# A change to a kernel

A Trainium2 kernel in raw Bass. Each change is traced through the code before it is run; then its result is given, and at the end why.

## The inputs

From the reference program:

~~~python
D_MODEL = 1024
BATCH = 1
SEQ = 4096
DEPTH = 1
DEC_BATCH = 8
DEC_SEQ = 16
PAST_LEN = 1024
CHUNK = 64
PLE_DIM = 256
H_A = 8
DK = 64
DV = 64
W_A = H_A * DV
QKV_A = 2 * H_A * DK + H_A * DV
CONV_W = 4
H_B = 8
D_B = 64
W_B = H_B * D_B
LEFT_CHUNKS = 8
BAND_PAST = LEFT_CHUNKS * CHUNK
MAX_REL = 128
N_REL = 2 * MAX_REL + 1
D_MIX = W_A + W_B
SPLIT_SIZES = (QKV_A, H_A, H_A, W_A, W_B, W_B, W_B, W_B)
D_PROJ = sum(SPLIT_SIZES)
EPS = 1e-6
kernel_name = 'hybrid_gdn_chunkband_streaming_step'
_drawn_inputs = setup_inputs
def setup_inputs(seed: int = 0) -> dict:
    key = jax.random.key(seed)
    ks = jax.random.split(key, 24)
    f32 = jnp.float32
    def nrm(k, shape, s):
        return jax.random.normal(k, shape, f32) * s
    wc = min(BAND_PAST, PAST_LEN)
    dt = jnp.exp(jax.random.uniform(ks[12], (DEPTH, H_A), f32, math.log(1e-3), math.log(1e-1)))
    return {
        'x_prompt': nrm(ks[0], (BATCH, SEQ, D_MODEL), 1.0),
        'x_sample': nrm(ks[1], (DEC_BATCH, DEC_SEQ, D_MODEL), 1.0),
        'state_conv': nrm(ks[2], (DEPTH, DEC_BATCH, CONV_W - 1, QKV_A), 1.0),
        'state_gdn': nrm(ks[3], (DEPTH, DEC_BATCH, H_A, DK, DV), 0.3),
        'cache_k': nrm(ks[4], (DEPTH, DEC_BATCH, wc, H_B, D_B), 1.0),
        'cache_v': nrm(ks[5], (DEPTH, DEC_BATCH, wc, H_B, D_B), 1.0),
        'p_prompt': nrm(ks[6], (DEPTH, BATCH, SEQ, PLE_DIM), 1.0),
        'p_sample': nrm(ks[7], (DEPTH, DEC_BATCH, DEC_SEQ, PLE_DIM), 1.0),
        'ln_g': 1.0 + nrm(ks[8], (DEPTH, D_MODEL), 0.05),
        'w_in': nrm(ks[9], (DEPTH, D_MODEL, D_PROJ), D_MODEL ** -0.5),
        'conv_w': nrm(ks[10], (DEPTH, CONV_W, QKV_A), CONV_W ** -0.5),
        'a_log': jnp.log(jax.random.uniform(ks[11], (DEPTH, H_A), f32, 1.0, 16.0)),
        'dt_bias': dt + jnp.log(-jnp.expm1(-dt)),
        'gdn_norm_g': 1.0 + nrm(ks[13], (DEPTH, DV), 0.05),
        'q_norm_g': 1.0 + nrm(ks[14], (DEPTH, D_B), 0.05),
        'k_norm_g': 1.0 + nrm(ks[15], (DEPTH, D_B), 0.05),
        'rel_bias': nrm(ks[16], (DEPTH, H_B, N_REL), 0.5),
        'w_out': nrm(ks[17], (DEPTH, D_MIX, D_MODEL), D_MIX ** -0.5),
        'w_ple_proj': nrm(ks[18], (DEPTH, PLE_DIM, D_MODEL), PLE_DIM ** -0.5),
        'ple_norm_g': 1.0 + nrm(ks[19], (DEPTH, D_MODEL), 0.05),
        'w_ple_gate': nrm(ks[20], (DEPTH, D_MODEL, D_MODEL), D_MODEL ** -0.5),
    }
def setup_inputs(seed=0):
    import zlib
    import numpy as np
    out = dict(_drawn_inputs(seed))
    spreads = {}
    factors = {'cache_k': 2.782,
     'gdn_norm_g': 3.034,
     'q_norm_g': 8.0,
     'rel_bias': 5.279,
     'ple_norm_g': 3.501}
    for name, (base, spread) in spreads.items():
        noise = np.random.default_rng([zlib.crc32(name.encode()), seed]).standard_normal(out[name].shape)
        drawn = base * np.exp(spread * noise) if base else spread * noise
        out[name] = jnp.asarray(drawn.astype(out[name].dtype))
    for name, factor in factors.items():
        out[name] = (out[name] * factor).astype(out[name].dtype)
    return out
~~~

## The kernel

This version passes the check below. Parts that the changes do not touch are left out, as marked.

~~~python
from contextlib import ExitStack
import concourse.bass as bass
import numpy as np
from concourse import mybir
F32 = mybir.dt.float32
F32R = mybir.dt.float32r
ACT = mybir.ActivationFunctionType
ALU = mybir.AluOpType
AX = mybir.AxisListType
P = 128
EPS = 1e-6
class Phase:
# ... lines 13 to 15 left out
    def sb(self, name, shape, dt=F32):
        return self.stack.enter_context(self.nc.sbuf_tensor(name, shape, dt))
    def ps(self, name, shape, dt=F32):
        return self.stack.enter_context(self.nc.psum_tensor(name, shape, dt))
    def sem(self, name):
        self.sems.append(self.nc.alloc_semaphore(name=name))
        return self.sems[-1]
# ... lines 23 to 25 left out
def waits_apart(eng, met, waits):
    regs = [(sem, value if isinstance(value, int) else eng.to_reg(value)) for sem, value in waits]
    eng.wait_ge(*met)
    for sem, value in regs:
        if not isinstance(value, int) or value > 0:
            eng.wait_ge(sem, value)
# ... lines 32 to 34 left out
def identity(eng, tile, filled):
    eng.memset(tile[:, :], 0.0).then_inc(filled, 1)
    eng.wait_ge(filled, 1)
    eng.affine_select(out=tile[:, :], in_=tile[:, :], compare_op=ALU.not_equal, fill=1.0, base=0,
                      pattern=[[-1, P]], channel_multiplier=1).then_inc(filled, 1)
def matmul3(nc, out, x_hi, x_lo, w_hi, w_lo, first, last):
    nc.tensor.matmul(out, x_hi, w_hi, start=first, stop=False)
    nc.tensor.matmul(out, x_hi, w_lo, start=False, stop=False)
    return nc.tensor.matmul(out, x_lo, w_hi, start=False, stop=last)
def load_weight(sp, k, stages, rows, there, lo_ok):
    if k >= len(stages):
        sp.wait_ge(lo_ok, k - len(stages) + 1)
    sp.dma_start(stages[k % len(stages)], rows).then_inc(there[k], 16)
def weight_hi(e, k, stages, hi, there, hi_ok):
    e.wait_ge(there[k], 16)
    e.activation(hi[k], stages[k % len(stages)], ACT.Copy).then_inc(hi_ok, 1)
def weight_lo(v, k, stages, hi, lo, hi_ok, lo_ok):
    v.wait_ge(hi_ok, k + 1)
    v.tensor_tensor(lo[k], stages[k % len(stages)], hi[k].bitcast(F32), ALU.subtract).then_inc(lo_ok, 1)
def project_a(nc, d, s):
    D, KT, QKV = s.D, s.D // P, s.QKV
    BLOCKS = s.SEQ // (2 * P)
    G = QKV // P
    HA, N, HALO, TAPS = s.HA, 2 * P, s.CONVW - 1, s.CONVW
    WCOLS = QKV + 2 * HA
    with ExitStack() as stack:
        ph = Phase(nc, stack)
        w_hi = ph.sb("a_w_hi", [P, KT, WCOLS], F32R)
# ... lines 63 to 69 stand in the diff
        act = [ph.sb(f"a_act{i}", [P, G, N]) for i in range(2)]
        taps = ph.sb("a_taps", [P, TAPS, G])
        lnT = ph.sb("a_lnT", [P, KT])
        ident = ph.sb("a_ident", [P, P])
        ssq = ph.sb("a_ssq", [P, 2])
        var = ph.sb("a_var", [P, 2])
        rstd = ph.sb("a_rstd", [P, 2])
        neg_half = ph.sb("a_neg_half", [P, 2])
        dt_b = ph.sb("a_dt", [2 * HA, 1])
        alog = ph.sb("a_alog", [2 * HA, 1])
# ... lines 80 to 88 stand in the diff
        consts = ph.sem("a_consts")
        filled = ph.sem("a_filled")
        cleared = ph.sem("a_cleared")
        rated = ph.sem("a_rated")
        w_in = [ph.sem(f"a_w_in{k}") for k in range(KT)]
        w_hi_ok = ph.sem("a_w_hi_ok")
        w_lo_ok = ph.sem("a_w_lo_ok")
        x_in = [ph.sem(f"a_x_in{i}") for i in range(2)]
        ssq_ok = ph.sem("a_ssq_ok")
        var_ok = ph.sem("a_var_ok")
        rstd_ok = ph.sem("a_rstd_ok")
        scaled = ph.sem("a_scaled")
        xT_ps = ph.sem("a_xT_ps")
        full_ok = ph.sem("a_full_ok")
        hi_ok = ph.sem("a_hi_ok")
        lo_ok = ph.sem("a_lo_ok")
# ... lines 105 to 109 left out
        ab_ok = ph.sem("a_ab_ok")
        ab_v = ph.sem("a_ab_v")
        ab_s = ph.sem("a_ab_s")
# ... lines 113 to 118 stand in the diff
        stages = [x[:, 0:WCOLS] for x in flat] + [x[:, WCOLS:2 * WCOLS] for x in flat[0:2]]
        block = stack.enter_context(nc.Block())
        @block.sync
        def _(sp):
            with nc.allow_non_contiguous_dma(reason="small per-channel constants, once"):
                sp.dma_start(lnT[:, :], d.ln_g.rearrange("(k p) -> p k", p=P)).then_inc(consts, 16)
                for j in range(TAPS):
                    sp.dma_start(taps[:, j, :], d.conv_w[j, :].rearrange("(g p) -> p g", p=P)).then_inc(consts, 16)
                sp.wait_ge(cleared, 2)
                sp.dma_start(dt_b[0:HA, :], d.dt_bias.rearrange("(h o) -> h o", o=1)).then_inc(consts, 16)
                sp.dma_start(alog[0:HA, :], d.a_log.rearrange("(h o) -> h o", o=1)).then_inc(consts, 16)
            for a in range(2):
                sp.dma_start(x_raw[a][:, :], d.x_p[a * P:(a + 1) * P, :]).then_inc(x_in[a], 16)
            for k in range(KT):
                load_weight(sp, k, stages, d.w_in[k * P:(k + 1) * P, 0:WCOLS], w_in, w_lo_ok)
            for a in range(2):
                sp.wait_ge(xT_ps, a + 1)
                sp.dma_start(x_raw[a][:, :], d.x_p[N + a * P:N + (a + 1) * P, :]).then_inc(x_in[a], 16)
            def load_ahead(b, src):
# ... lines 138 to 143 stand in the diff
                sp.dma_start(d.betaT[:, bass.ds(b * N, n)], beta[HA:2 * HA, 0:n]).then_inc(ab_stored, 16)
            def store(b, par):
                sp.wait_ge(silu, G * (b + 1))
                sp.dma_start(d.qkvT[:, bass.ds(b * N, N)].rearrange("(g p) t -> p g t", p=P),
                             act[par][:, :, :]).then_inc(stored[par], 16)
                store_ab(b, N)
            with sp.Fori(0, BLOCKS // 2 - 1) as i:
# ... lines 151 to 159 stand in the diff
            store(BLOCKS - 1, 1)
            sp.wait_ge(evac, 4 + G * (BLOCKS + 1))
            sp.dma_start(d.rawT_s.rearrange("(g p) t -> p g t", p=P), raw[0][:, :, HALO:HALO + P]).then_inc(last_rows, 16)
            store_ab(BLOCKS, P)
            for par in range(2):
# ... lines 165 to 170 stand in the diff
            pool.memset(neg_half[:, :], -0.5).then_inc(filled, 1)
            pool.wait_ge(filled, 3)
            def norm(t, a):
                waits_apart(pool, (filled, 3), [(ssq_ok, t + 1)])
                pool.tensor_scalar(var[:, a:a + 1], ssq[:, a:a + 1], 1.0 / D, EPS, ALU.mult, ALU.add).then_inc(var_ok, 1)
                pool.wait_ge(var_ok, t + 1)
                pool.tensor_tensor(rstd[:, a:a + 1], var[:, a:a + 1], neg_half[:, a:a + 1], ALU.pow).then_inc(rstd_ok, 1)
            for a in range(2):
                norm(a, a)
            with pool.Fori(0, BLOCKS) as b:
# ... lines 181 to 183 left out
        def _(e):
            e.sem_inc(evac, 4)
            e.wait_ge(consts, 16 * (TAPS + 3))
            e.activation(rate[:, :], alog[:, :], ACT.Exp).then_inc(rated, 1)
            def square(t, b, a, first=False):
                e.wait_ge(x_in[a], 16 * (b + 1))
                if not first:
                    e.wait_ge(ssq_ok, t)
                e.activation(squares[:, :], x_raw[a][:, :], ACT.Square, accum_out=ssq[:, a:a + 1]).then_inc(ssq_ok, 1)
            def scale(t, a):
                e.wait_ge(rstd_ok, t + 1)
# ... lines 195 to 201 stand in the diff
            scale(1, 1)
            for k in range(KT):
                weight_hi(e, k, stages, parts_hi, w_in, w_hi_ok)
                if k == 3:
                    split_hi(0, 0, 0)
                if k == 5:
                    split_hi(1, 0, 1)
            def run_block(b, par, tail=False):
                def conv_silu(g):
                    e.wait_ge(conv, TAPS * (G * b + g + 1))
                    e.activation(act[par][:, g, :], act[par][:, g, :], ACT.Silu).then_inc(silu, 1)
                for g in range(G):
# ... lines 214 to 217 left out
                    if not tail:
# ... lines 219 to 224 left out
                        if g == 4:
                            split_hi(2 * b + 2, 1 - par, 0)
                        if g == 5:
                            square(2 * b + 3, b + 1, 1)
                        if g == 6:
                            scale(2 * b + 3, 1)
                        if g == 9:
                            split_hi(2 * b + 3, 1 - par, 1)
                if not tail:
                    conv_silu(G - 1)
                    e.wait_ge(evac, 4 + G * (b + 1))
# ... lines 236 to 241 stand in the diff
            with e.Fori(0, BLOCKS // 2) as i:
                for par in range(2):
                    run_block(2 * i + par, par)
            run_block(BLOCKS, 0, tail=True)
        @block.tensor
        def _(pe):
            pe.wait_ge(filled, 2)
            def transposes(t, a):
                pe.wait_ge(scaled, t + 1)
                after_none(pe, full_ok, t)
                for k in range(KT):
                    last = nc.tensor.transpose(psT[:, k * P:(k + 1) * P], x_raw[a][:, k * P:(k + 1) * P], ident[:, :])
                last.then_inc(xT_ps, 1)
# ... lines 255 to 275 left out
            run_block(BLOCKS, 0, tail=True)
        @block.vector
        def _(v):
# ... lines 279 to 283 left out
            v.memset(gate[:, 0:N:P], 0.0).then_inc(cleared, 1)
            v.memset(gate_s[:, 0:N:s.DECT], 0.0).then_inc(cleared, 1)
            v.sem_inc(stored[0], 16)
# ... lines 287 to 310 stand in the diff
            v.memset(raw[0][:, :, 0:HALO], 0.0).then_inc(halo_ok, 1)
            def convolve(b, i, par, g):
                v.wait_ge(evac, 4 + G * b + g + 1)
# ... lines 314 to 318 left out
                v.tensor_scalar(out, raw[par][:, g, 0:N], taps[:, 0, g:g + 1], None, ALU.mult).then_inc(conv, 1)
# ... lines 320 to 323 left out
            def decays(b, gates, n):
                at = V_AB * b
# ... lines 326 to 341 left out
                v.tensor_scalar(g_[:, :], rx[:, :], rate[:, :], -1.0, ALU.mult, ALU.mult).then_inc(ab_v, 1)
                v.wait_ge(ab_v, at + 8)
                v.wait_ge(ab_stored, 32 * (b + 1))
                v.tensor_tensor_scan(gc[:, :], gates[:, :], g_[:, :], 0.0, ALU.mult, ALU.add).then_inc(ab_v, 1)
                v.tensor_scalar(bden[:, :], en[:, :], 1.0, None, ALU.add).then_inc(ab_v, 1)
                v.wait_ge(ab_v, at + 10)
                v.reciprocal(beta[:, :], bden[:, :]).then_inc(ab_v, 1)
            v.wait_ge(rated, 1)
            with v.Fori(0, BLOCKS // 2) as i:
                for par in range(2):
                    b = 2 * i + par
# ... lines 353 to 612 stand in the diff
    R = NS * HALO
    BANK = 512
    with ExitStack() as stack:
        ph = Phase(nc, stack)
        xs = ph.sb("c_xs", [P, G, NS, HALO + TS])
        fresh = ph.sb("c_fresh", [P, G, P])
        last = ph.sb("c_last", [P, G, HALO])
# ... lines 620 to 625 left out
        ident = ph.sb("c_ident", [P, P])
# ... lines 627 to 630 left out
        filled = ph.sem("c_filled")
# ... lines 632 to 637 left out
        stored = ph.sem("c_stored")
# ... lines 639 to 657 left out
        def _(pe):
# ... lines 659 to 664 left out
            for g in range(G):
                at = slice(g % 4 * P, (g % 4 + 1) * P)
# ... lines 667 to 723 left out
def delta(nc, d, s):
    NT = s.SEQ // P
    H, C = s.HA, s.DV
    PAIRS, GH = H // 2, H // 2
    W = H * C
# ... lines 729 to 738 left out
    with ExitStack() as stack:
        ph = Phase(nc, stack)
# ... lines 741 to 743 left out
        ident = ph.sb("d_ident", [P, P])
# ... lines 745 to 751 left out
        ssq = ph.sb("d_ssq", [P, 2 * H])
        var = ph.sb("d_var", [P, 2 * H])
# ... lines 754 to 764 left out
        KT = three("KT", [P, PAIRS, P])
# ... lines 766 to 773 left out
        T = ph.sb("d_T", [P, H, P])
# ... lines 775 to 789 left out
        consts = ph.sem("d_consts")
        filled = ph.sem("d_filled")
# ... lines 792 to 844 left out
        stored = [ph.sem(f"d_stored{i}") for i in range(3)]
# ... lines 846 to 862 left out
        def _(sp):
            sp.dma_start(masks[:, :, :], d.masks[:, 0:M_LEVEL + NL, :]).then_inc(consts, 16)
            sp.dma_start(gain[:, :], d.gdn_g.partition_broadcast(P)).then_inc(consts, 16)
            def load(a, t):
                at = bass.ds(t * P, P)
# ... lines 868 to 873 left out
            def store(a):
                sp.wait_ge(v_out, a.t + 4)
                sp.dma_start(d.mixed[bass.ds(a.t * P, P), 0:W], out[a.b][:, :]).then_inc(stored[a.b], 16)
# ... lines 877 to 955 left out
        def _(e):
            e.wait_ge(cleared, 4)
            def squares(a):
# ... lines 959 to 979 left out
            def take(a, kind, lv, g):
                n = SETS.index((kind, lv, g))
                e.wait_ge(t_l, NSETS * a.t + n + 1)
                dst = T if kind == "T" else P1
                e.activation(dst[:, g * GH:(g + 1) * GH, :], ps_l[n % 4][:, :].rearrange("p (h n) -> p h n", h=GH),
                             ACT.Copy).then_inc(l_s, 1)
# ... lines 986 to 1208 left out
            def take(a, kind, lv, g):
                n = SETS.index((kind, lv, g))
                x = TT[a.b][:, g * GH:(g + 1) * GH, :]
                v.wait_ge(t_l, NSETS * a.t + n + 1)
                v.tensor_tensor(x, x, ps_l[n % 4][:, :].rearrange("p (h n) -> p h n", h=GH), ALU.subtract).then_inc(l_v, 1)
# ... lines 1214 to 1294 left out
def delta_sample(nc, d, s):
    H, C = s.HA, s.DV
    PAIRS, GH = H // 2, H // 2
    W = H * C
    NS, TS = s.DECB, s.DECT
# ... lines 1300 to 1316 left out
        ph = Phase(nc, stack)
        masks = ph.sb("e_masks", [P, M_OWN + 1, P])
        ident = ph.sb("e_ident", [P, P])
# ... lines 1320 to 1327 left out
        ssq, var, rn = (ph.sb(f"e_{k}", [P, 2 * H]) for k in ("ssq", "var", "rn"))
# ... lines 1329 to 1332 left out
        KT, QT, KS, QS = (ph.sb(f"e_{k}", [P, PAIRS, P]) for k in ("KT", "QT", "KS", "QS"))
        right = ph.sb("e_right", [P, PAIRS, 4, P])
        dd, DT, base, TT, T, P1 = (ph.sb(f"e_{k}", [P, H, P]) for k in ("dd", "DT", "base", "TT", "T", "P1"))
# ... lines 1336 to 1341 left out
        ps = [ph.ps(f"e_ps{i}", [P, 512]) for i in range(8)]
# ... lines 1343 to 1349 left out
        stored = ph.sem("e_stored")
        LOADS = 6 + NS
# ... lines 1352 to 1422 left out
            def transposes(bank, src):
                for p in range(PAIRS):
                    last = nc.tensor.transpose(ps[bank][:, p * P:(p + 1) * P], src(p), ident[:, :])
                last.then_inc(t_ok, 1)
# ... lines 1427 to 1612 left out
    H, N = s.HB, s.NREL
    with ExitStack() as stack:
        ph = Phase(nc, stack)
        ext = ph.sb("r_ext", [H, s.EXT])
        loaded, filled, stored = ph.sem("r_loaded"), ph.sem("r_filled"), ph.sem("r_stored")
# ... lines 1618 to 1631 left out
    eng.affine_select(out=tile[:, :], in_=tile[:, :], compare_op=ALU.not_equal, fill=1.0, base=1 - P,
                      pattern=[[1, P]], channel_multiplier=1).then_inc(filled, 1)
def attend(nc, d, s):
    NT = s.SEQ // P
    H, C = s.HB, s.DB
    PAIRS, W = H // 2, H * C
    BACK = s.BAND // P
    KEYS = s.BAND + P
# ... lines 1640 to 1644 left out
        ph = Phase(nc, stack)
        KT = ph.sb("f_KT", [P, PAIRS, s.SEQ])
        V = ph.sb("f_V", [P, NT, W])
# ... lines 1648 to 1661 left out
        ident = ph.sb("f_ident", [P, P])
# ... lines 1663 to 1669 left out
        consts, filled = ph.sem("f_consts"), ph.sem("f_filled")
# ... lines 1671 to 1687 left out
        stored = [ph.sem(f"f_stored{i}") for i in range(2)]
# ... lines 1689 to 1719 left out
            def store(a):
                sp.wait_ge(out_ok, a.t + 1)
                sp.dma_start(d.mixed[slice(a.t * P, (a.t + 1) * P), W:2 * W], out[a.b][:, :]).then_inc(stored[a.b], 16)
# ... lines 1723 to 1954 left out
def attend_sample(nc, d, s):
    NS, TS = s.DECB, s.DECT
    H, C = s.HB, s.DB
    PAIRS, W = H // 2, H * C
    KT, KEYS = s.BAND // P, s.BAND + TS
# ... lines 1960 to 1964 left out
        ph = Phase(nc, stack)
        rows = ph.sb("g_rows", [P, 2 * W])
# ... lines 1967 to 1987 left out
        ident, anti = ph.sb("g_ident", [P, P]), ph.sb("g_anti", [P, P])
# ... lines 1989 to 1993 left out
        consts, filled, cleared = ph.sem("g_consts"), ph.sem("g_filled"), ph.sem("g_cleared")
# ... lines 1995 to 2004 left out
        stored = ph.sem("g_stored")
# ... lines 2006 to 2016 left out
        HALF = KEYS // 2
# ... lines 2018 to 2205 left out
def combine(nc, d, s):
    D, KT = s.D, s.D // P
# ... lines 2208 to 2210 left out
    TILES = s.SEQ // P + 1
    BANK = 512
    HALVES = D // BANK
    WEIGHTS = PT + MT + KT
    LOOP = (TILES - 5) // 2
    assert (TILES - 5) % 2 == 0 and MIX == D
    with ExitStack() as stack:
        ph = Phase(nc, stack)
        w_hi = ph.sb("h_w_hi", [P, WEIGHTS, D], F32R)
        w_lo = ph.sb("h_w_lo", [P, WEIGHTS, D], F32R)
# ... lines 2221 to 2234 left out
        squares = ph.sb("h_squares", [P, D], mybir.dt.bfloat16)
        ssq, var, rstd, exponent = (ph.sb(f"h_{k}", [P, 1]) for k in ("ssq", "var", "rstd", "exponent"))
        ident = ph.sb("h_ident", [P, P])
        psT = ph.ps("h_psT", [P, D])
# ... lines 2239 to 2241 left out
        consts = ph.sem("h_consts")
        filled = ph.sem("h_filled")
        w_in = [ph.sem(f"h_w_in{k}") for k in range(WEIGHTS)]
        w_hi_ok = ph.sem("h_w_hi_ok")
        w_lo_ok = ph.sem("h_w_lo_ok")
        m_in = [ph.sem(f"h_m_in{i}") for i in range(2)]
        x_in = ph.sem("h_x_in")
# ... lines 2249 to 2256 left out
        stored = [ph.sem(f"h_stored{i}") for i in range(2)]
        parts_hi, parts_lo = ([w[:, k, :] for k in range(WEIGHTS)] for w in (w_hi, w_lo))
        stages = [y[0][:, :], y[1][:, :], e[:, :], sig[:, :]]
        def weight(k):
            if k < MT:
                return d.w_out[k * P:(k + 1) * P, :]
            if k < PT + MT:
                return d.w_ple[(k - MT) * P:(k - MT + 1) * P, :]
            return d.w_gate[(k - PT - MT) * P:(k - PT - MT + 1) * P, :]
# ... lines 2266 to 2276 left out
        def rows(prompt, sample, a):
# ... lines 2278 to 2282 left out
        def _(sp):
# ... lines 2284 to 2286 left out
            def load_x(a):
                sp.dma_start(x[:, :], rows(d.x_p, d.x_s, a)).then_inc(x_in, 16)
# ... lines 2289 to 2468 left out
def build(nc, args, outs, s, masks):
# ... lines 2470 to 2472 left out
    d.x_p, d.x_s = x_prompt[0], x_sample.rearrange("b t c -> (b t) c")
    d.ln_g, d.w_in, d.conv_w, d.a_log, d.dt_bias = ln_g[0], w_in[0], conv_w[0], a_log[0], dt_bias[0]
# ... lines 2475 to 2484 left out
    def scratch(name, shape):
        return nc.dram_tensor(name, shape, F32, kind="Internal").ap()
    T = s.SEQ + P
    d.qkvT = scratch("qkvT", [s.QKV, T])
    d.gcT = scratch("gcT", [s.HA, T])
    d.betaT = scratch("betaT", [s.HA, T])
# ... lines 2491 to 2496 stand in the diff
    d.rows_b = scratch("rows_b", [T, 5 * s.HB * s.DB])
    project_a(nc, d, s)
    project_b(nc, d, s)
# ... lines 2500 to 2508 left out
    _, s.SEQ, s.D = inputs["x_prompt"].shape
    s.DECB, s.DECT, _ = inputs["x_sample"].shape
    _, s.CONVW, s.QKV = inputs["conv_w"].shape
    s.HA = inputs["a_log"].shape[1]
    _, s.HB, s.NREL = inputs["rel_bias"].shape
    _, _, s.BAND, _, s.DB = inputs["cache_k"].shape
# ... lines 2515 to 2536 left out
~~~

## The check

Each version is built for the chip and then run in the instruction-level simulator with its race detector on. The run must end, and the outputs must be finite and agree with the reference within bounds. A version can fail by a data race, a semaphore race, a deadlock, NaN or inf, wrong values, a read of memory that it has not written, or a refusal by the build. The simulator fills memory that was never written with NaN and refuses most reads of bytes that still belong to an earlier tile.

## Change 1, to the kernel above

~~~diff
--- before.py
+++ after.py
@@ -63,7 +63,7 @@
         w_lo = ph.sb("a_w_lo", [P, KT, WCOLS], F32R)
         x_raw = [ph.sb(f"a_x{i}", [P, D]) for i in range(2)]
         squares = ph.sb("a_squares", [P, D], mybir.dt.bfloat16)
-        x_full = ph.sb("a_x_full", [P, KT, P])
+        x_full = [ph.sb(f"a_x_full{i}", [P, KT, P]) for i in range(2)]
         xT_hi = [ph.sb(f"a_xT_hi{i}", [P, KT, N], F32R) for i in range(2)]
         xT_lo = [ph.sb(f"a_xT_lo{i}", [P, KT, N], F32R) for i in range(2)]
         raw = [ph.sb(f"a_raw{i}", [P, G, HALO + N]) for i in range(2)]
@@ -80,9 +80,9 @@
         rate = ph.sb("a_rate", [2 * HA, 1])
         gate = ph.sb("a_gate", [2 * HA, N])
         gate_s = ph.sb("a_gate_s", [2 * HA, N])
-        xa, na, u, en, w, ln_w, c, sp_, gc, beta = (ph.sb(f"a_{k}", [2 * HA, N]) for k in (
-            "xa", "na", "u", "en", "w", "ln_w", "c", "softplus", "gc", "beta"))
-        nx, rx, g_, bden = sp_, c, ln_w, w
+        xa, na, u, en, w, ln_w, c, sp_, gc = (ph.sb(f"a_{k}", [2 * HA, N]) for k in (
+            "xa", "na", "u", "en", "w", "ln_w", "c", "softplus", "gc"))
+        nx, rx, g_, bden, beta = sp_, c, ln_w, w, en
         psT = ph.ps("a_psT", [P, KT * P])
         psG = [ph.ps(f"a_psG{i}", [P, 512]) for i in range(4)]
         psAB = ph.ps("a_psAB", [P, 512])
@@ -113,6 +113,7 @@
         stored = [ph.sem(f"a_stored{i}") for i in range(2)]
         ab_stored = ph.sem("a_ab_stored")
         last_rows = ph.sem("a_last_rows")
+        spilled = [ph.sem(f"a_spilled{i}") for i in range(2)]
         V_AB, S_AB = 11, 3
         flat = [x[i][:, :, :].rearrange("p g n -> p (g n)") for x in (raw, act) for i in range(2)]
         parts_hi, parts_lo = ([w[:, k, :] for k in range(KT)] for w in (w_hi, w_lo))
@@ -138,6 +139,12 @@
                 for a in range(2):
                     sp.wait_ge(xT_ps, 2 * b + a + 3)
                     sp.dma_start(x_raw[a][:, :], src(a)).then_inc(x_in[a], 16)
+            def spill(b):
+                for a in range(2):
+                    sp.wait_ge(full_ok, 2 * b + a + 1)
+                    sp.dma_start(d.xT[bass.ds(2 * b + a, 1), :, :, :].rearrange("o p k t -> (o p) k t"),
+                                 x_full[a][:, :, :]).then_inc(spilled[a], 16)
+            spill(0)
             def store_ab(b, n):
                 sp.wait_ge(ab_v, V_AB * (b + 1))
                 sp.dma_start(d.gcT[:, bass.ds(b * N, n)], gc[0:HA, 0:n]).then_inc(ab_stored, 16)
@@ -151,9 +158,12 @@
                 for par in range(2):
                     b = 2 * i + par
                     load_ahead(b, lambda a: d.x_p[bass.ds((b + 2) * N + a * P, P), :])
+                    spill(b + 1)
                     store(b, par)
             load_ahead(BLOCKS - 2, lambda a: d.x_s)
+            spill(BLOCKS - 1)
             store(BLOCKS - 2, 0)
+            spill(BLOCKS)
             with nc.allow_non_contiguous_dma(reason="three columns, once"):
                 sp.wait_ge(evac, 4 + G * BLOCKS)
                 sp.dma_start(d.lastT.rearrange("(g p) t -> p g t", p=P), raw[1][:, :, N:]).then_inc(last_rows, 16)
@@ -165,6 +175,8 @@
                 sp.wait_ge(stored[par], 16 * (1 + BLOCKS // 2))
             sp.wait_ge(ab_stored, 32 * (BLOCKS + 2))
             sp.wait_ge(last_rows, 32)
+            for a in range(2):
+                sp.wait_ge(spilled[a], 16 * (BLOCKS + 1))
         @block.gpsimd
         def _(pool):
             identity(pool, ident, filled)
@@ -195,7 +207,7 @@
                 e.activation(x_raw[a][:, :], x_raw[a][:, :], ACT.Copy, scale=rstd[:, a:a + 1]).then_inc(scaled, 1)
             def split_hi(t, par, a):
                 e.wait_ge(full_ok, t + 1)
-                e.activation(xT_hi[par][:, :, a * P:(a + 1) * P], x_full[:, :, :], ACT.Copy).then_inc(hi_ok, 1)
+                e.activation(xT_hi[par][:, :, a * P:(a + 1) * P], x_full[a][:, :, :], ACT.Copy).then_inc(hi_ok, 1)
             square(0, 0, 0, first=True)
             square(1, 0, 1)
             scale(0, 0)
@@ -236,6 +248,7 @@
                     e.activation(raw[1 - par][:, :, 0:HALO], raw[par][:, :, N:], ACT.Copy).then_inc(halo_ok, 1)
                 e.wait_ge(ab_v, V_AB * b + 3)
                 e.activation(u[:, :], na[:, :], ACT.Exp).then_inc(ab_s, 1)
+                e.wait_ge(ab_stored, 32 * (b + 1))
                 e.activation(en[:, :], xa[:, :], ACT.Exp, scale=-1.0).then_inc(ab_s, 1)
                 e.wait_ge(ab_v, V_AB * b + 4)
                 e.activation(ln_w[:, :], w[:, :], ACT.Ln).then_inc(ab_s, 1)
@@ -287,24 +300,24 @@
             v.sem_inc(stored[1], 16)
             v.sem_inc(ab_stored, 32)
             v.wait_ge(consts, 16 * (TAPS + 3))
-            def full(t, first=False):
+            def full(t, a, b=None):
                 v.wait_ge(xT_ps, t + 1)
-                if not first:
-                    v.wait_ge(lo_ok, t)
-                v.tensor_tensor(x_full[:, :, :], psT[:, :].rearrange("p (k n) -> p k n", k=KT),
+                if b is not None:
+                    v.wait_ge(spilled[a], 16 * (b + 1))
+                v.tensor_tensor(x_full[a][:, :, :], psT[:, :].rearrange("p (k n) -> p k n", k=KT),
                                 lnT[:, :].unsqueeze(2).to_broadcast([P, KT, P]), ALU.mult).then_inc(full_ok, 1)
             def split_lo(t, par, a):
                 v.wait_ge(hi_ok, t + 1)
-                v.tensor_tensor(xT_lo[par][:, :, a * P:(a + 1) * P], x_full[:, :, :],
+                v.tensor_tensor(xT_lo[par][:, :, a * P:(a + 1) * P], x_full[a][:, :, :],
                                 xT_hi[par][:, :, a * P:(a + 1) * P].bitcast(F32), ALU.subtract).then_inc(lo_ok, 1)
             for k in range(KT):
                 weight_lo(v, k, stages, parts_hi, parts_lo, w_hi_ok, w_lo_ok)
                 if k == 2:
-                    full(0, first=True)
+                    full(0, 0)
                 if k == 3:
                     split_lo(0, 0, 0)
                 if k == 4:
-                    full(1)
+                    full(1, 1)
                 if k == 5:
                     split_lo(1, 0, 1)
             v.wait_ge(w_lo_ok, KT)
@@ -353,260 +366,228 @@
                     for g in range(G):
                         convolve(b, i, par, g)
                         if g == 3:
-                            full(2 * b + 2)
+                            full(2 * b + 2, 0, b)
                         if g == 4:
                             split_lo(2 * b + 2, 1 - par, 0)
                         if g == 8:
-                            full(2 * b + 3)
+                            full(2 * b + 3, 1, b)
                         if g == 9:
                             split_lo(2 * b + 3, 1 - par, 1)
                     decays(b, gate, N)
             decays(BLOCKS, gate_s, P)
 def project_b(nc, d, s):
     D, KT = s.D, s.D // P
-    TILES = s.SEQ // P
+    TILES = s.SEQ // P + 1
     W = s.HB * s.DB
-    SEG = 5
-    ZA, Q, K, V, ZB = range(SEG)
+    ZA, Q, K, V, ZB = range(5)
     FIRST = s.QKV + 2 * s.HA
     H, DB = s.HB, s.DB
+    LEAD, XBUFS, BANKS, STAGES = 3, 3, 8, 4
+    LOADS = (Q, K, V, ZA, ZB)
+    SLOT = {Q: 0, K: 1, V: 2, ZA: 0, ZB: 1}
+    visits = [(t, (Q, K)) for t in range(TILES)]
+    visits += [(t, (V,) if t < LEAD else (V, ZA)) for t in range(TILES)] + [(t, (ZA,)) for t in range(LEAD)]
+    visits += [(t, (ZB,)) for t in range(TILES)]
+    units = [(n, seg) for seg in (Q, K) for n in range(LEAD)]
+    units += [(n, seg) for n in range(LEAD, len(visits)) for seg in visits[n][1]]
+    ends = {n: u for u, (n, seg) in enumerate(units)}
+    heads_done = [u for u, (n, seg) in enumerate(units) if seg in (Q, K)]
+    plain_done = [u for u, (n, seg) in enumerate(units) if seg not in (Q, K)]
+    nth = {seg: [u for u, (n, x) in enumerate(units) if x == seg] for seg in LOADS}
+    used = {ZA: nth[Q][-1] + 1, ZB: nth[K][-1] + 1}
+    behind = {ZA: nth[Q][-1], ZB: nth[V][8]}
     with ExitStack() as stack:
         ph = Phase(nc, stack)
-        w_hi = ph.sb("b_w_hi", [P, KT, SEG * W], F32R)
-        w_lo = ph.sb("b_w_lo", [P, KT, SEG * W], F32R)
-        x_raw = [ph.sb(f"b_x{i}", [P, D]) for i in range(2)]
-        squares = ph.sb("b_squares", [P, D], mybir.dt.bfloat16)
-        x_full = ph.sb("b_x_full", [P, KT, P])
-        xT_hi = [ph.sb(f"b_xT_hi{i}", [P, KT, P], F32R) for i in range(2)]
-        xT_lo = [ph.sb(f"b_xT_lo{i}", [P, KT, P], F32R) for i in range(2)]
-        rows = ph.sb("b_rows", [P, SEG, W])
-        HALF = SEG * W // 2
-        spare = ph.sb("b_spare", [P, HALF])
-        head_sq = [spare[:, i * W:(i + 1) * W] for i in range(2)]
+        w_hi = [ph.sb(f"b_w_hi{i}", [P, KT, W], F32R) for i in range(3)]
+        w_lo = [ph.sb(f"b_w_lo{i}", [P, KT, W], F32R) for i in range(3)]
+        stage = [ph.sb(f"b_stage{i}", [P, W]) for i in range(STAGES)]
+        x_full = [ph.sb(f"b_x_full{i}", [P, KT, P]) for i in range(2)]
+        xT_hi = [ph.sb(f"b_xT_hi{i}", [P, KT, P], F32R) for i in range(XBUFS)]
+        xT_lo = [ph.sb(f"b_xT_lo{i}", [P, KT, P], F32R) for i in range(XBUFS)]
+        rows = [[ph.sb(f"b_rows{seg}_{i}", [P, W]) for i in range(2)] for seg in range(5)]
+        head_sq = [ph.sb(f"b_head_sq{i}", [P, W]) for i in range(2)]
         head_ms = [ph.sb(f"b_head_ms{i}", [P, H]) for i in range(2)]
         head_var = [ph.sb(f"b_head_var{i}", [P, H]) for i in range(2)]
         head_rstd = [ph.sb(f"b_head_rstd{i}", [P, H]) for i in range(2)]
         norm_g = ph.sb("b_norm_g", [P, 2, DB])
-        lnT = ph.sb("b_lnT", [P, KT])
-        ident = ph.sb("b_ident", [P, P])
-        ssq = ph.sb("b_ssq", [P, 2])
-        var = ph.sb("b_var", [P, 2])
-        rstd = ph.sb("b_rstd", [P, 2])
         neg_half = ph.sb("b_neg_half", [P, H])
-        psT = ph.ps("b_psT", [P, KT * P])
-        psP = [ph.ps(f"b_psP{i}", [P, W]) for i in range(SEG)]
+        psP = [ph.ps(f"b_psP{i}", [P, W]) for i in range(BANKS)]
         consts = ph.sem("b_consts")
         filled = ph.sem("b_filled")
-        w_in = [ph.sem(f"b_w_in{k}") for k in range(2 * KT)]
+        w_in = [ph.sem(f"b_w_in{i}") for i in range(STAGES)]
         w_hi_ok = ph.sem("b_w_hi_ok")
         w_lo_ok = ph.sem("b_w_lo_ok")
         x_in = [ph.sem(f"b_x_in{i}") for i in range(2)]
-        ssq_ok = ph.sem("b_ssq_ok")
-        var_ok = ph.sem("b_var_ok")
-        rstd_ok = ph.sem("b_rstd_ok")
-        scaled = ph.sem("b_scaled")
-        xT_ps = ph.sem("b_xT_ps")
-        full_ok = ph.sem("b_full_ok")
         hi_ok = ph.sem("b_hi_ok")
         lo_ok = ph.sem("b_lo_ok")
         prod = ph.sem("b_prod")
-        read = [ph.sem(f"b_read{i}") for i in range(SEG)]
+        taken = ph.sem("b_taken")
         sq_ok = ph.sem("b_sq_ok")
         ms_ok = ph.sem("b_ms_ok")
         head_var_ok = ph.sem("b_head_var_ok")
         head_rstd_ok = ph.sem("b_head_rstd_ok")
+        normed = ph.sem("b_normed")
         gained = ph.sem("b_gained")
-        stored = ph.sem("b_stored")
-        flat = rows[:, :, :].rearrange("p s n -> p (s n)")
-        stages = [flat[:, 0:HALF], flat[:, HALF:], spare[:, :]]
-        parts_hi, parts_lo = ([w[:, k, h * HALF:(h + 1) * HALF] for k in range(KT) for h in range(2)] for w in (w_hi, w_lo))
+        stored = [[ph.sem(f"b_stored{seg}_{i}") for i in range(2)] for seg in range(5)]
         block = stack.enter_context(nc.Block())
+        def buffer(u):
+            i = nth[units[u][1]].index(u)
+            return i % 2, i // 2
+        def out_free(eng, u):
+            k, before = buffer(u)
+            if before:
+                eng.wait_ge(stored[units[u][1]][k], 16 * before)
         @block.sync
         def _(sp):
-            with nc.allow_non_contiguous_dma(reason="small per-channel constants, once"):
-                sp.dma_start(lnT[:, :], d.ln_g.rearrange("(k p) -> p k", p=P)).then_inc(consts, 16)
+            def load_x(n):
+                if n >= 2:
+                    sp.wait_ge(lo_ok, n - 1)
+                sp.dma_start(x_full[n % 2][:, :, :], d.xT[visits[n][0]]).then_inc(x_in[n % 2], 16)
+            def load_w(seg):
+                at = FIRST + seg * W
+                for k in range(KT):
+                    m = KT * LOADS.index(seg) + k
+                    if m >= STAGES:
+                        sp.wait_ge(w_lo_ok, m - STAGES + 1)
+                    sp.dma_start(stage[m % STAGES][:, :], d.w_in[k * P:(k + 1) * P, at:at + W]).then_inc(w_in[m % STAGES], 16)
+            def store(u):
+                n, seg = units[u]
+                k, before = buffer(u)
+                if seg in (Q, K):
+                    sp.wait_ge(gained, heads_done.index(u) + 1)
+                else:
+                    sp.wait_ge(taken, plain_done.index(u) + 1)
+                t = visits[n][0]
+                sp.dma_start(d.rows_b[t * P:(t + 1) * P, seg * W:(seg + 1) * W], rows[seg][k][:, :]).then_inc(stored[seg][k], 16)
+            load_x(0)
+            load_w(Q)
             for n, g in enumerate((d.q_g, d.k_g)):
                 sp.dma_start(norm_g[:, n, :], g.partition_broadcast(P)).then_inc(consts, 16)
-            for a in range(2):
-                sp.dma_start(x_raw[a][:, :], d.x_p[a * P:(a + 1) * P, :]).then_inc(x_in[a], 16)
-            for k in range(2 * KT):
-                at = FIRST + k % 2 * HALF
-                load_weight(sp, k, stages, d.w_in[k // 2 * P:(k // 2 + 1) * P, at:at + HALF], w_in, w_lo_ok)
-            sp.wait_ge(xT_ps, 1)
-            sp.dma_start(x_raw[0][:, :], d.x_p[2 * P:3 * P, :]).then_inc(x_in[0], 16)
-            def tile_io(t, par, src):
-                if src is not None:
-                    sp.wait_ge(xT_ps, t + 2)
-                    sp.dma_start(x_raw[1 - par][:, :], src).then_inc(x_in[1 - par], 16)
-                waits_apart(sp, (consts, 16), [(read[seg], t + 2) for seg in (ZA, V, ZB)])
-                sp.wait_ge(gained, 2 * (t + 1))
-                sp.dma_start(d.rows_b[bass.ds(t * P, P), :], flat).then_inc(stored, 16)
-            with sp.Fori(0, TILES // 2 - 2) as i:
-                for par in range(2):
-                    t = 2 * i + par
-                    tile_io(t, par, d.x_p[bass.ds((t + 3) * P, P), :])
-            tile_io(TILES - 4, 0, d.x_p[(TILES - 1) * P:TILES * P, :])
-            tile_io(TILES - 3, 1, d.x_s)
-            tile_io(TILES - 2, 0, None)
-            tile_io(TILES - 1, 1, None)
-            tile_io(TILES, 0, None)
-            sp.wait_ge(stored, 16 * (TILES + 2))
+            load_x(1)
+            load_w(K)
+            load_x(2)
+            load_x(3)
+            load_x(4)
+            lag = 2
+            for u, (n, seg) in enumerate(units):
+                if u == ends[n] and n + 5 < len(visits):
+                    load_x(n + 5)
+                if u >= lag:
+                    store(u - lag)
+                if u == LEAD:
+                    load_w(V)
+                for x in (ZA, ZB):
+                    if u == behind[x] + 1:
+                        sp.wait_ge(prod, used[x])
+                        load_w(x)
+            for u in range(len(units) - lag, len(units)):
+                store(u)
+            for seg in range(5):
+                for k in range(2):
+                    sp.wait_ge(stored[seg][k], 16 * ((TILES + 1 - k) // 2))
         @block.gpsimd
         def _(pool):
-            identity(pool, ident, filled)
             pool.memset(neg_half[:, :], -0.5).then_inc(filled, 1)
-            pool.wait_ge(filled, 3)
-            def norm(t, a):
-                waits_apart(pool, (filled, 3), [(ssq_ok, t + 1)])
-                pool.tensor_scalar(var[:, a:a + 1], ssq[:, a:a + 1], 1.0 / D, EPS, ALU.mult, ALU.add).then_inc(var_ok, 1)
-                pool.wait_ge(var_ok, t + 1)
-                pool.tensor_tensor(rstd[:, a:a + 1], var[:, a:a + 1], neg_half[:, 0:1], ALU.pow).then_inc(rstd_ok, 1)
-            def head_norms(t):
-                for n in range(2):
-                    waits_apart(pool, (filled, 3), [(ms_ok, 2 * t + n + 1)])
-                    pool.tensor_scalar(head_var[n][:, :], head_ms[n][:, :], 1.0 / DB, EPS, ALU.mult, ALU.add)\
-                        .then_inc(head_var_ok, 1)
-                    pool.wait_ge(head_var_ok, 2 * t + n + 1)
-                    pool.tensor_tensor(head_rstd[n][:, :], head_var[n][:, :], neg_half[:, :], ALU.pow)\
-                        .then_inc(head_rstd_ok, 1)
-            norm(0, 0)
-            with pool.Fori(0, TILES // 2) as i:
-                for par in range(2):
-                    t = 2 * i + par
-                    norm(t + 1, 1 - par)
-                    head_norms(t)
-            head_norms(TILES)
+            pool.wait_ge(consts, 32)
+            pool.wait_ge(filled, 1)
+            def split_lo(n):
+                pool.wait_ge(hi_ok, n + 1)
+                pool.tensor_tensor(xT_lo[n % XBUFS][:, :, :], x_full[n % 2][:, :, :], xT_hi[n % XBUFS][:, :, :].bitcast(F32),
+                                   ALU.subtract).then_inc(lo_ok, 1)
+            for n in range(XBUFS):
+                split_lo(n)
+            for u, (n, seg) in enumerate(units):
+                if seg in (Q, K):
+                    i = heads_done.index(u)
+                    x = i % 2
+                    pool.wait_ge(ms_ok, i + 1)
+                    pool.tensor_scalar(head_var[x][:, :], head_ms[x][:, :], 1.0 / DB, EPS, ALU.mult, ALU.add).then_inc(head_var_ok, 1)
+                    pool.wait_ge(head_var_ok, i + 1)
+                    pool.tensor_tensor(head_rstd[x][:, :], head_var[x][:, :], neg_half[:, :], ALU.pow).then_inc(head_rstd_ok, 1)
+                    out = rows[seg][buffer(u)[0]][:, :].rearrange("p (h c) -> p h c", h=H)
+                    g = 0 if seg == Q else 1
+                    pool.wait_ge(normed, i + 1)
+                    pool.tensor_tensor(out, out, norm_g[:, g:g + 1, :].to_broadcast([P, H, DB]), ALU.mult).then_inc(gained, 1)
+                if u == ends[n] and n + XBUFS < len(visits):
+                    split_lo(n + XBUFS)
         @block.scalar
         def _(e):
-            def square(t, n, a, first=False):
-                e.wait_ge(x_in[a], 16 * n)
-                if not first:
-                    e.wait_ge(ssq_ok, t)
-                e.activation(squares[:, :], x_raw[a][:, :], ACT.Square, accum_out=ssq[:, a:a + 1]).then_inc(ssq_ok, 1)
-            def scale(t, a):
-                e.wait_ge(rstd_ok, t + 1)
-                e.activation(x_raw[a][:, :], x_raw[a][:, :], ACT.Copy, scale=rstd[:, a:a + 1]).then_inc(scaled, 1)
-            def split_hi(t, par):
-                e.wait_ge(full_ok, t + 1)
-                e.activation(xT_hi[par][:, :, :], x_full[:, :, :], ACT.Copy).then_inc(hi_ok, 1)
-            square(0, 1, 0, first=True)
-            scale(0, 0)
-            for k in range(KT):
-                for n in (2 * k, 2 * k + 1):
-                    weight_hi(e, n, stages, parts_hi, w_in, w_hi_ok)
-                if k == 0:
-                    split_hi(0, 0)
-            def run_tile(t, i, par, tail=False):
-                def take(seg, func):
-                    e.wait_ge(prod, SEG * t + seg + 1)
-                    e.activation(rows[:, seg, :], psP[seg][:, :], func).then_inc(read[seg], 1)
-                if not tail:
-                    square(t + 1, i + 1 + par, 1 - par)
-                    scale(t + 1, 1 - par)
-                e.wait_ge(stored, 16 * (t + 1))
-                take(ZA, ACT.Silu)
-                for n, seg in enumerate((Q, K)):
-                    e.wait_ge(prod, SEG * t + seg + 1)
-                    e.activation(head_sq[n], psP[seg][:, :], ACT.Square).then_inc(sq_ok, 1)
-                if not tail:
-                    split_hi(t + 1, 1 - par)
-                take(V, ACT.Copy)
-                take(ZB, ACT.Silu)
-            with e.Fori(0, TILES // 2) as i:
-                for par in range(2):
-                    run_tile(2 * i + par, i, par)
-            run_tile(TILES, TILES // 2, 0, tail=True)
+            def weight(seg):
+                for k in range(KT):
+                    m = KT * LOADS.index(seg) + k
+                    e.wait_ge(w_in[m % STAGES], 16 * (m // STAGES + 1))
+                    e.activation(w_hi[SLOT[seg]][:, k, :], stage[m % STAGES][:, :], ACT.Copy).then_inc(w_hi_ok, 1)
+            def split_hi(n):
+                e.wait_ge(x_in[n % 2], 16 * (n // 2 + 1))
+                e.activation(xT_hi[n % XBUFS][:, :, :], x_full[n % 2][:, :, :], ACT.Copy).then_inc(hi_ok, 1)
+            split_hi(0)
+            weight(Q)
+            split_hi(1)
+            weight(K)
+            split_hi(2)
+            for u, (n, seg) in enumerate(units):
+                if u == LEAD:
+                    weight(V)
+                for x in (ZA, ZB):
+                    if u == behind[x] + 2:
+                        weight(x)
+                e.wait_ge(prod, u + 1)
+                if seg in (Q, K):
+                    i = heads_done.index(u)
+                    if i >= 2:
+                        e.wait_ge(ms_ok, i - 1)
+                    e.activation(head_sq[i % 2][:, :], psP[u % BANKS][:, :], ACT.Square).then_inc(sq_ok, 1)
+                else:
+                    out_free(e, u)
+                    e.activation(rows[seg][buffer(u)[0]][:, :], psP[u % BANKS][:, :],
+                                 ACT.Copy if seg == V else ACT.Silu).then_inc(taken, 1)
+                if u == ends[n] and n + XBUFS < len(visits):
+                    split_hi(n + XBUFS)
         @block.tensor
         def _(pe):
-            pe.wait_ge(filled, 2)
-            def transposes(t, a, first=False):
-                pe.wait_ge(scaled, t + 1)
-                if not first:
-                    pe.wait_ge(full_ok, t)
+            for u, (n, seg) in enumerate(units):
+                pe.wait_ge(lo_ok, n + 1)
+                if u >= BANKS:
+                    v = u - BANKS
+                    if v in heads_done:
+                        pe.wait_ge(normed, heads_done.index(v) + 1)
+                    else:
+                        pe.wait_ge(taken, plain_done.index(v) + 1)
+                x_hi, x_lo = xT_hi[n % XBUFS], xT_lo[n % XBUFS]
+                hi, lo = w_hi[SLOT[seg]], w_lo[SLOT[seg]]
                 for k in range(KT):
-                    last = nc.tensor.transpose(psT[:, k * P:(k + 1) * P], x_raw[a][:, k * P:(k + 1) * P], ident[:, :])
-                last.then_inc(xT_ps, 1)
-            transposes(0, 0, first=True)
-            pe.wait_ge(lo_ok, 1)
-            for seg in range(SEG):
-                pe.wait_ge(read[seg], 1)
-            for k in range(KT):
-                pe.wait_ge(w_lo_ok, 2 * k + 2)
-                for seg in range(SEG):
-                    cols = slice(seg * W, (seg + 1) * W)
-                    last = matmul3(nc, psP[seg][:, :], xT_hi[0][:, k, :], xT_lo[0][:, k, :], w_hi[:, k, cols],
-                                   w_lo[:, k, cols], k == 0, k == KT - 1)
-                    if k == KT - 1:
-                        last.then_inc(prod, 1)
-                if k == 1:
-                    transposes(1, 1)
-            def run_tile(t, par, tail=False):
-                pe.wait_ge(lo_ok, t + 1)
-                for seg in range(SEG):
-                    pe.wait_ge(read[seg], t + 1)
-                    cols = slice(seg * W, (seg + 1) * W)
-                    for k in range(KT):
-                        last = matmul3(nc, psP[seg][:, :], xT_hi[par][:, k, :], xT_lo[par][:, k, :], w_hi[:, k, cols],
-                                       w_lo[:, k, cols], k == 0, k == KT - 1)
-                    last.then_inc(prod, 1)
-                    if seg == 1 and not tail:
-                        transposes(t + 1, 1 - par)
-            run_tile(1, 1)
-            with pe.Fori(0, TILES // 2 - 1) as i:
-                for par in range(2):
-                    run_tile(2 * i + (2 + par), par)
-            run_tile(TILES, 0, tail=True)
+                    if u == nth[seg][0]:
+                        pe.wait_ge(w_lo_ok, KT * LOADS.index(seg) + k + 1)
+                    last = matmul3(nc, psP[u % BANKS][:, :], x_hi[:, k, :], x_lo[:, k, :], hi[:, k, :], lo[:, k, :],
+                                   k == 0, k == KT - 1)
+                last.then_inc(prod, 1)
         @block.vector
         def _(v):
-            for seg in range(SEG):
-                v.sem_inc(read[seg], 1)
-            v.sem_inc(stored, 16)
-            v.wait_ge(consts, 48)
-            def full(t, first=False):
-                v.wait_ge(xT_ps, t + 1)
-                if not first:
-                    v.wait_ge(lo_ok, t)
-                v.tensor_tensor(x_full[:, :, :], psT[:, :].rearrange("p (k n) -> p k n", k=KT),
-                                lnT[:, :].unsqueeze(2).to_broadcast([P, KT, P]), ALU.mult).then_inc(full_ok, 1)
-            def split_lo(t, par):
-                v.wait_ge(hi_ok, t + 1)
-                v.tensor_tensor(xT_lo[par][:, :, :], x_full[:, :, :], xT_hi[par][:, :, :].bitcast(F32),
-                                ALU.subtract).then_inc(lo_ok, 1)
-            for k in range(KT):
-                if k == 0:
-                    full(0, first=True)
-                for n in (2 * k, 2 * k + 1):
-                    weight_lo(v, n, stages, parts_hi, parts_lo, w_hi_ok, w_lo_ok)
-                if k == 0:
-                    split_lo(0, 0)
-            def run_tile(t, par, tail=False):
-                def head_sums(n):
-                    v.wait_ge(sq_ok, 2 * t + n + 1)
-                    v.tensor_reduce(head_ms[n][:, :], head_sq[n].rearrange("p (h c) -> p h c", h=H), AX.X,
-                                    ALU.add).then_inc(ms_ok, 1)
-                def normalise(n, seg):
-                    out = rows[:, seg, :].rearrange("p (h c) -> p h c", h=H)
-                    v.wait_ge(head_rstd_ok, 2 * t + n + 1)
-                    if n == 0:
-                        v.wait_ge(stored, 16 * (t + 1))
-                    v.tensor_tensor(out, psP[seg][:, :].rearrange("p (h c) -> p h c", h=H),
-                                    head_rstd[n][:, :].unsqueeze(2).to_broadcast([P, H, DB]), ALU.mult)\
-                        .then_inc(read[seg], 1)
-                    v.wait_ge(read[seg], t + 2)
-                    v.tensor_tensor(out, out, norm_g[:, n:n + 1, :].to_broadcast([P, H, DB]), ALU.mult)\
-                        .then_inc(gained, 1)
-                head_sums(0)
-                if not tail:
-                    full(t + 1)
-                head_sums(1)
-                normalise(0, Q)
-                if not tail:
-                    split_lo(t + 1, 1 - par)
-                normalise(1, K)
-            with v.Fori(0, TILES // 2) as i:
-                for par in range(2):
-                    run_tile(2 * i + par, par)
-            run_tile(TILES, 0, tail=True)
+            def weight(seg):
+                for k in range(KT):
+                    m = KT * LOADS.index(seg) + k
+                    v.wait_ge(w_hi_ok, m + 1)
+                    v.tensor_tensor(w_lo[SLOT[seg]][:, k, :], stage[m % STAGES][:, :], w_hi[SLOT[seg]][:, k, :].bitcast(F32),
+                                    ALU.subtract).then_inc(w_lo_ok, 1)
+            weight(Q)
+            weight(K)
+            for i, u in enumerate(heads_done):
+                n, seg = units[u]
+                x = i % 2
+                if i == LEAD:
+                    weight(V)
+                out = rows[seg][buffer(u)[0]][:, :].rearrange("p (h c) -> p h c", h=H)
+                v.wait_ge(sq_ok, i + 1)
+                if i >= 2:
+                    v.wait_ge(head_var_ok, i - 1)
+                v.tensor_reduce(head_ms[x][:, :], head_sq[x][:, :].rearrange("p (h c) -> p h c", h=H), AX.X,
+                                ALU.add).then_inc(ms_ok, 1)
+                v.wait_ge(head_rstd_ok, i + 1)
+                out_free(v, u)
+                v.tensor_tensor(out, psP[u % BANKS][:, :].rearrange("p (h c) -> p h c", h=H),
+                                head_rstd[x][:, :].unsqueeze(2).to_broadcast([P, H, DB]), ALU.mult).then_inc(normed, 1)
+            weight(ZA)
+            weight(ZB)
 def sample_conv(nc, d, s):
     G, TAPS, HALO = s.QKV // P, s.CONVW, s.CONVW - 1
     NS, TS = s.DECB, s.DECT
@@ -2491,6 +2472,7 @@
     d.lastT = scratch("lastT", [s.QKV, s.CONVW - 1])
     d.rawT_s = scratch("rawT_s", [s.QKV, P])
     d.mixed = scratch("mixed", [T, 2 * s.HB * s.DB])
+    d.xT = scratch("xT", [T // P + 1, P, s.D // P, P])
     d.masks = masks
     s.EXT = 3 * P
     d.rel_ext = scratch("rel_ext", [s.HB, s.EXT])
~~~

### Trace

1. The hunks in diff order.
- project_a: `x_full` becomes two tiles, indexed by `a`.
- project_a: `beta` becomes an alias of `en`; one [16, 256] tile goes.
- New semaphores `spilled[0..1]`; sync gains `spill(b)`, which stores `x_full[a]` to `d.xT` on `full_ok`. It is placed before the loop, inside it, and twice after, with final waits.
- Scalar `split_hi` reads `x_full[a]`; scalar gains `e.wait_ge(ab_stored, 32 * (b + 1))` before writing `en`.
- Vector `full` drops `v.wait_ge(lo_ok, t)` and gains a `spilled[a]` wait; `split_lo` reads `x_full[a]`.
- project_b is rewritten: fully unrolled visits and units, three weight slots, four stages, three xT buffers, eight PSUM banks, ten row buffers, and new `w_in`, `taken`, `normed` and `stored` semaphores.
- build: `d.xT` is a [T//P + 1, P, D//P, P] scratch.

2. Space in project_a, bytes per partition:
- Weights 2 x 8 x 1552 x 4 = 99328; `x_raw` 8192; `squares` 2048; `x_full` 8192.
- xT hi and lo 32768; `raw` 2 x 12432 = 24864; `act` 24576. Running total 199968.
- `taps` 192, `lnT` 32, `ident` 512, four [P,2] tiles 32, three one-column tiles 12: 200748.
- `gate` and `gate_s` 2048, nine tiles of 1024 = 9216: 212012.

The Trainium skill's SBUF size table leaves 224 - 16, about 208 KiB, or about 212,800 bytes. That is about 800 bytes of room. Padding each small tile to 32 bytes adds roughly 200, so it fits. A separate `beta` would have gone over, which explains the alias.

3. Does the alias lose `en`? `bden` reads `en`, then `v.wait_ge(ab_v, at + 10)` precedes `v.reciprocal(beta[:, :], bden[:, :])`. Both sync stores of block b-1 then follow `ab_v`. Scalar rewrites `en` in block b only at `ab_stored` 32(b+1), which is 32 from `sem_inc` plus 32b from b stores. For b=0 the value is 32, for b=1 it is 64, and for the tail b=16 it is 544, reached by `store_ab(15)`. Sync issues that before it waits for evac of the tail. Lines 326 to 341 are left out; the printed readers of `en` are ordered.

4. Is `x_full[a]` overwritten too early? `full(2b+2, 0, b)` waits for `spilled[0]` 16(b+1). At b=0 that is 16, given by `spill(0)`, which needs `full_ok` 1, met during the weight prologue. At b=7 it is 128, from spills 0 to 7. At b=15 it is 256, the sixteenth spill, `spill(15)`. Scalar's read of t-2 is covered because vector's own `split_lo(t-2)` waited on `hi_ok`. Vector's own read at `split_lo(t-2)` sits before many convolve waits on `evac` of block b; the matmul lines behind `evac` are left out.

5. Can `spill(b+1)` ahead of `store(b)` block project_a? It needs `full_ok` 2b+4, produced at g=8 of vector block b. That block needs `act[par]` stored from b-2 and nothing from `store(b)`. Spills are 0, 1..14, 15, 16: 17 of them, matching `16 * (BLOCKS + 1)`. The highest tile index is 33, and xT has 4224/128 + 1 = 34 slots. In bounds and finite.

6. project_b tables. TILES = 33; visits = 33 + 33 + 3 + 33 = 102. Units: u0..2 = Q of n 0..2, u3..5 = K of n 0..2, u6, u7 = Q, K of n=3, up to u65; total 165. So `ends[0]` = 3, `ends[1]` = 4, `ends[2]` = 5, `ends[3]` = 7. `psP` fills 8 banks of 2 KiB, which is all of PSUM. SBUF sits well below the limit: 98304 + 8192 + 8192 + 24576 + 20480 + 4096.

7. project_b prologue.
- Sync: `load_x(0)`, `load_w(Q)` (m=4..7 wait `w_lo_ok` 1..4), norms, `load_x(1)`, `load_w(K)` (waits up to 12), then `load_x(2)`, `(3)`, `(4)` wait `lo_ok` 1, 2, 3.
- Scalar: `split_hi(0)`, Q, `split_hi(1)`, K, `split_hi(2)`.
- Vector: Q, K.
- Pool: `split_lo` 0, 1, 2, giving `lo_ok` = 3.

Each wait here is met: `load_x(4)` needs `split_lo(2)`, which needs `split_hi(2)`, whose x came from `load_x(2)`. Stage counters agree: w_in[m%4] reaches 16(m//4+1).

8. Units 0 to 2. Vector at i=2 needs `stored[Q][0]` 16 through `out_free`; sync issues `store(0)` in its pass u=2 once `gained` is 1. Pool gains u0, u1, u2. This moves on.

9. Unit 3, per engine: can all pass it?
- Sync, u=3: units[3] = (0, K), so `u == ends[n]` holds and `load_x(n + 5)` = `load_x(5)` runs first: `sp.wait_ge(lo_ok, n - 1)` is lo_ok 4. `store(1)` and `if u == LEAD: load_w(V)` come after it.
- Pool: the fourth `lo_ok` is `split_lo(3)`, issued at the end of its u=3 pass. Ahead of it stands `pool.wait_ge(ms_ok, i + 1)` = ms_ok 4.
- Vector: ms_ok 4 is the reduce at i=3. Ahead of it, `if i == LEAD: weight(V)` waits w_hi_ok 17 (m = 16).
- Scalar: w_hi_ok 17 comes from `weight(V)` at u=3, whose first wait is w_in[0] at 16 x (16//4 + 1) = 80. `split_hi(3)` stands later still.
- w_in[0] has 64 after m=0, 4, 8, 12; the fifth increment is m=16, inside sync's `load_w(V)`, which is behind the lo_ok 4 wait.

The circle closes: sync on pool, pool on vector, vector on scalar, scalar on sync.

10. Could another increment open it? `lo_ok` is raised only in pool's `split_lo`: three before the units, the next at u=3. `w_in` is raised only in `load_w`. PE running ahead raises only `prod`. No schedule avoids the cycle.

11. Remaining places, briefly. ZA reloads slot 0 after `prod` 65 and ZB slot 1 after `prod` 66, so the old weights are no longer read. Bank reuse waits on `normed` or `taken` eight units back. Pool operands are all SBUF, which suits its lack of a PSUM port.

12. Ranking: project_a appears ordered and fits. The four-engine cycle in project_b at unit 3 is certain on every schedule and precedes any wrong output. The forecast is a deadlock.

Verdict before the run: it deadlocks (chance of passing: 3 in 100).

### Result

The version deadlocked.

~~~text
DeadlockException: Deadlock detected!
simulate(): machine quiescent with 68 timeline(s) still parked — deadlock:
  core 0 I-2502: parked on SemWait { wait: SyncWait { sync_type: semaphore, id: 111, ant_name: Some("b_lo_ok"), wait_mode: sem_ge_imm, wait_value: Some(4), wait_reg: None }, receive_overhead_ns: 0 }
  core 0 I-3113: parked on SemWait { wait: SyncWait { sync_type: semaphore, id: 115, ant_name: Some("b_ms_ok"), wait_mode: sem_ge_imm, wait_value: Some(4), wait_reg: None }, receive_overhead_ns: 35 }
  core 0 I-3736: parked on SemWait { wait: SyncWait { sync_type: semaphore, id: 102, ant_name: Some("b_w_in0"), wait_mode: sem_ge_imm, wait_value: Some(80), wait_reg: None }, receive_overhead_ns: 8 }
[cut]
~~~

## Trying a fix

Step 9 found this circle: the message's b_lo_ok 4, b_ms_ok 4 and b_w_in0 80 are its sync, pool and scalar waits. The added load_x(n + 5) must follow load_w(V). It must also follow store: load_x(7) in pass 5 would otherwise block store(3), which unit 5 needs.

~~~diff
--- before.py
+++ after.py
@@ -471,10 +471,10 @@
             lag = 2
             for u, (n, seg) in enumerate(units):
-                if u == ends[n] and n + 5 < len(visits):
-                    load_x(n + 5)
                 if u >= lag:
                     store(u - lag)
                 if u == LEAD:
                     load_w(V)
+                if u == ends[n] and n + 5 < len(visits):
+                    load_x(n + 5)
                 for x in (ZA, ZB):
                     if u == behind[x] + 1:
~~~

Load V now needs only units 0 to 2, and lo_ok 4 follows. In every pass store(u - 2) precedes the x load, which covers output reuse at distance two: units 5, 68, 130, 131 and the ZB run. The ZA and ZB loads keep their place after load_x, at passes 65 and 80. No space or count changes. What remains is a race or value fault hidden by the early stop, such as a wrong value from project_a's left-out lines. Chance of passing: 85 in 100.

The patched version passed the check.

The patched version passed the check; it was not run on a chip. The patch cures the fault and keeps every load, store and wait of the change. It gives up issuing `load_x(n + 5)` ahead of `store(u - lag)` in the same pass. The second circle, at pass 5, is read from the code: no run tested the move behind `load_w(V)` alone. The forecast names the left-out lines of `project_a` only as a risk.

## Why change 1 failed

Each engine queue issues in order, so a wait holds back everything behind it, and a load on the same queue that feeds the awaited increment must stand ahead of that wait. This rule comes from the code and the message. The old `project_b` issued every weight load before its tile loop. A chip would likely hang too (not run): the Trainium skill's page on hangs lists unsatisfiable semaphore waits as a usual cause.

The trace in hindsight. The verdict of a deadlock was right. Step 9 decided it, and its arithmetic recounts correctly; step 10 rightly finds no other raiser of `lo_ok` or `w_in`. The trace stopped at unit 3 and did not reach the order of store and x load at unit 5.

Steps 3 and 4 left parts open because the middle of `decays` and PE's `run_block` are not printed. The patched version keeps all of `project_a`, the aliased `beta`, the tight space of step 2 and the reuse waits of step 11. The check therefore accepts them; that is no proof for a chip.

To carry over. When a rewrite interleaves weight loads, stores and activation prefetches on one in-order queue, check at each unit where they meet that the transfer issued first does not wait for an increment that needs a load or store behind it.
